# A change to a kernel

A Trainium2 kernel in raw Bass. Each change is traced through the code before it is run; then its result is given, and at the end why.

## The inputs

From the reference program:

~~~python
D_MODEL = 1024
BATCH = 1
SEQ = 512
DEPTH = 1
N_ATTN_HEADS = 8
HEAD_DIM = 64
ATTN_WIDTH = N_ATTN_HEADS * HEAD_DIM
N_CONV_GROUPS = 8
CONV_GROUP_DIM = 64
CONV_WIDTH = N_CONV_GROUPS * CONV_GROUP_DIM
CONV_KSIZE = 3
D_FF = 2816
Q_BLOCK = 128
N_SUBLAYERS = 3
N_MOD = 3
EPS = 1e-6
FFN_RES_WEIGHT = 0.5
MIX_IN_WIDTH = 3 * CONV_WIDTH + 3 * ATTN_WIDTH + 2 * D_MODEL
CHUNK = 64
PLE_DIM = 256
GMLP_GROUPS = 8
GMLP_GROUP_DIM = 128
GMLP_WIDTH = GMLP_GROUPS * GMLP_GROUP_DIM
GMLP_BLOCK = 128
FOX_HEADS = 16
FOX_HEAD_DIM = 64
FOX_WIDTH = FOX_HEADS * FOX_HEAD_DIM
CONV_WIDTH_2 = 3
N_BRANCH = 2
IN_COLS = 2 * GMLP_WIDTH + 3 * FOX_WIDTH + FOX_HEADS + N_BRANCH * D_MODEL
_drawn_inputs = setup_inputs
def setup_inputs(seed=0):
    out = dict(first_inputs(seed))
    for name, value in second_inputs(seed + 1).items():
        if name != "x":
            out[name + "_2"] = value
    return out
def setup_inputs(seed=0):
    import zlib
    import numpy as np
    out = dict(_drawn_inputs(seed))
    spreads = {}
    factors = {'norm1_g': 8.0,
     'norm2_g': 6.278,
     'b_merge': 8.0,
     'norm3_g': 45.82,
     'norm_mix_g_2': 4.313,
     'gmlp_ln_g_2': 8.0,
     'gmlp_ln_b_2': 8.0,
     'norm_ffn_g_2': 12.215,
     'conv_b_2': 12.459,
     'norm_ple_g_2': 200.0,
     'norm_final_g_2': 22.534,
     'gmlp_b_s_2': 3.014,
     'p_2': 8.0,
     'w_ple_2': 8.0,
     'w_ple_gate_2': 8.0}
    for name, (base, spread) in spreads.items():
        noise = np.random.default_rng([zlib.crc32(name.encode()), seed]).standard_normal(out[name].shape)
        drawn = base * np.exp(spread * noise) if base else spread * noise
        out[name] = __import__('jax').numpy.asarray(drawn.astype(out[name].dtype))
    for name, factor in factors.items():
        out[name] = (out[name] * factor).astype(out[name].dtype)
    return out
~~~

## The kernel

This version passes the check below. Parts that the changes do not touch are left out, as marked.

~~~python
from collections import deque
from contextlib import ExitStack
import numpy as np
from concourse import mybir
ACT = mybir.ActivationFunctionType
ALU = mybir.AluOpType
F32 = mybir.dt.float32
F32R = mybir.dt.float32r
BF16 = mybir.dt.bfloat16
P = 128
T = 512
D = 1024
ND = D // P
NFF = 22
HALF = NFF // 2
NB = T // P
EPS = 1e-6
# ... lines 18 to 24 stand in the diff
NVEC = 0
# ... lines 26 to 31 left out
    VEC[_name] = NVEC
# ... lines 33 to 35 left out
BOTH = (0, 1)
class Signal:
    def __init__(self, handle):
        self.handle, self.n, self.at = handle, 0, {}
    def inc(self, *keys, by=1):
        self.n += by
        for key in keys:
            assert self.at.get(key, self.n) == self.n, key
            self.at[key] = self.n
        return self.handle, by
# ... lines 46 to 50 left out
    def wait_ge(self, signal, key):
        if self.counting:
            return
        value = signal.at[key]
        if self.seen.get(id(signal), 0) < value:
            self.seen[id(signal)] = value
            self.engine.wait_ge(signal.handle, value)
# ... lines 58 to 69 left out
    def next(self):
        b = self.ids[self.i % len(self.ids)]
        self.i += 1
        return b
def halves_of(half):
    return BOTH if half is None else (half,)
def columns(half):
    return FULL if half is None else HALVES[half]
def chunks(name, n=ND, col=0):
    return [(k, name, col + P * k) for k in range(n)]
def mod_col(s, n, d):
# ... lines 81 to 91 stand in the diff
def weight_stream(io):
# ... lines 93 to 99 left out
    def some_ada():
        if left:
            ada(left.pop(0))
    def ffn_tiles(tag, w_gu, w_dn, first=0, between=lambda: None):
        for h in range(2):
            for m in range(HALF * h, HALF * (h + 1)):
# ... lines 106 to 112 stand in the diff
                between()
    first = deque(FIRST_COLS)
    for x in FIRST_STREAM:
        if x == "a":
            ada(first.popleft())
        elif x == "pt":
            weight(x, io["pt"])
        elif x[:3] == "ple":
# ... lines 121 to 131 stand in the diff
            some_ada()
# ... lines 133 to 168 left out
    out, due, done, last = [], float(skip), 0, 24 * n_tiles
    def matmul():
        nonlocal done
        if done and done % 24 == 0:
            out.append(("end", done // 24 - 1))
        if done < last:
            out.append(("mm", done))
        done += 1
# ... lines 177 to 231 left out
    out, later, when = [], deque(), {}
# ... lines 233 to 253 left out
    out, later = [], deque()
# ... lines 255 to 279 left out
def block_kernel(nc, io):
    ctx = ExitStack()
    base = (nc.sbuf_base + 63) // 64 * 64
    def sb(name, shape, dt, at):
        return nc.alloc_sbuf_tensor_at(name, shape, dt, offset=base + at)
# ... lines 285 to 292 stand in the diff
    def const(name, shape, dt):
        nonlocal cat
        n = 2 if dt == BF16 else 4
        for s in shape[1:]:
            n *= s
        t = sb(name, shape, dt, cat)
        cat += (n + 31) // 32 * 32
        return t
    vecs = const("vecs_t", [P, NVEC], F32)
# ... lines 302 to 304 left out
    gfold = const("gfold_t", [P, ND], F32)
    ident = const("ident_t", [P, P], F32)
    ident_b = const("ident_b", [P, P], BF16)
    mask_b = const("mask_b", [P, P], BF16)
    mask1_b = const("mask1_b", [P, P], BF16)
    ones = const("ones_t", [P, 1], F32)
# ... lines 311 to 316 stand in the diff
    inv2 = const("inv2_t", [P, NB], F32)
    b_f = const("b_f_t", [16, 1], F32)
# ... lines 319 to 325 left out
    late = cat
    negone = const("negone_t", [P, P], F32)
# ... lines 328 to 334 stand in the diff
    sq = [ar(f"sq{i}", [P, T], F32, 64 + 2 * i) for i in range(2)]
    sq2 = [ar(f"sqb{i}", [P, T], F32, 76 + 2 * i) for i in range(2)]
    ssq = [ar("ssq0", [P, T], F32, 68), ar("ssq1", [P, T], F32, 74)]
    u0 = [ar(f"u0_{i}", [P, T // 2], F32, 70 + i) for i in range(4)]
    ple_s = [ar(f"ple_s{i}", [P, ND // 2, T], F32, 56 + 14 * i) for i in range(2)]
    bs_all = ar("bs_all", [P, ND, P], F32, 56)
    ws_s = ar("ws_s", [P, ND, P], F32, 70)
# ... lines 342 to 349 stand in the diff
    act_lo = ar("act_lo", [P, HALF, T], F32R, 22)
# ... lines 351 to 399 left out
    bank = [ctx.enter_context(nc.psum_tensor(f"bank{i}", [P, T], F32)) for i in range(8)]
    ncs = nc.dram_tensor("ncs_scratch", [16, T], F32, kind="Internal").ap()
    ple_d = nc.dram_tensor("ple_scratch", [P, ND, T], F32, kind="Internal").ap()
    e_d = nc.dram_tensor("e_scratch", [P, ND, P], F32, kind="Internal").ap()
    signals = []
    def signal(name):
        signals.append(Signal(ctx.enter_context(nc.semaphore(name))))
        return signals[-1]
    def f32(ap):
        return ap.bitcast(F32)
    def vec(name, i):
        c = VEC[name] + i
        return vecs[:, c:c + 1]
    stream = weight_stream(io)
    names = [x[1] for x in stream if x[0] == "w"]
    split_index = {name: j for j, name in enumerate(names)}
# ... lines 416 to 428 stand in the diff
    raw_before, split_place, split_before = {}, {}, {}
# ... lines 430 to 453 left out
    def raw_landed(i):
        return s_raw[raw_place(i)]
    s_w_hi, s_w_lo, s_ada = signal("s_w_hi"), signal("s_w_lo"), signal("s_ada")
    s_vecs, s_c = signal("s_vecs"), signal("s_c")
    s_x = [signal(f"s_x{i}") for i in range(4)]
    s_ws_in, s_lnb_in, s_bs_in, s_bf_in = signal("s_ws_in"), signal("s_lnb_in"), signal("s_bs_in"), signal("s_bf_in")
    s_ple_out, s_ple_in, s_e_out, s_e_in = signal("s_ple_out"), signal("s_ple_in"), signal("s_e_out"), signal("s_e_in")
    s_ws2_in, s_ncs_out = signal("s_ws2_in"), signal("s_ncs_out")
    s_cum = [signal(f"s_cum{i}") for i in range(4)]
    s_result = signal("s_result")
    s_out = signal("s_out")
    BANK = {}
    s_const, s_ident, s_mask, s_tri = signal("s_const"), signal("s_ident"), signal("s_mask"), signal("s_tri")
    s_ws_mask, s_e = signal("s_ws_mask"), signal("s_e")
# ... lines 468 to 473 stand in the diff
    s_kl_zero = signal("s_kl_zero")
    s_v_act, s_v_dve = signal("s_v_act"), signal("s_v_dve")
# ... lines 476 to 487 left out
    def x_ready(stage, d):
        return (s_x[d // 2], 0) if stage == "n0" else (s_res, (stage, d, 0))
    def ssq_done(stage, d):
        return s_ssq_dve if stage == "n0" or d == ND - 1 else s_ssq_pool
# ... lines 492 to 500 left out
    ob_x = Operand(ob_hi, ob_lo, lambda k, h: (s_o_hi, ("b", k)), lambda k, h: (s_o_lo, ("b", k)))
# ... lines 502 to 507 stand in the diff
    mix2_scalar, scalar_when = mix2_scalar_order(mix2_events)
    mix2_vector = mix2_vector_order(mix2_events, scalar_when)
    A0, A1, A2, AO = 4, 5, 6, 7
    COL = {0: (A0, 0, 0), 1: (A1, 0, 512), 3: (A1, 384, 896), 2: (A2, 0, 1024)}
# ... lines 512 to 519 left out
        if stage in ("n1", "n3", "n5"):
# ... lines 521 to 524 left out
    first_tiles = {"n1": ("m12", "m16", "m13", "m17"), "n2": ("2g0", "2u0", "2g1", "2u1"),
                   "n3": ("n16", "n24", "n17", "n25"), "n4": ("3g0", "3u0", "3g1", "3u1"),
                   "n5": ("pg0", "pg1", "pg2", "pg3")}
    def conv_step(j):
        return divmod(3 * (j % 4) + 2 - j // 4, 3)
    def tensor_program(e, counting):
        q = Waits(e, counting)
        frees = {b: [] for b in range(8)}
        def open_bank(b):
            for s, key in frees[b]:
                q.wait_ge(s, key)
        def one(b, piece, part, x, half, start, stop, done=()):
# ... lines 537 to 549 left out
        def single(b, key, pieces, x, half=None, tail=0, used=()):
# ... lines 551 to 563 left out
        def some(gen, n):
            for _ in range(n):
                next(gen, None)
# ... lines 567 to 570 left out
            def chunk(k, half=None):
                for b, name in zip(bs, tiles):
                    for part in (0, 2, 1):
                        end = k == ND - 1 and part == 1
                        done = [(name, None), ("used", name)] if end and half != 0 else ()
                        one(b, (k, name, P * k), part, x, half, k == 0 and part == 0 and half != 1, end, done)
                if k == ND - 1 and half != 0:
                    for b, name in zip(bs, tiles):
                        BANK[name, None] = b
                        frees[b] = freed(name)
# ... lines 581 to 586 left out
        def natural(key, tiles, x, ids, freed):
# ... lines 588 to 591 left out
            for j, name in enumerate(tiles):
                for y in range(2):
                    k = 2 * j + y
                    for i, b in enumerate(bs):
                        for part in (0, 2, 1):
# ... lines 597 to 603 left out
                            if part == 1 and y == 1 and (i == NB - 1 or j == len(tiles) - 1):
                                done = [((key, i), None)] if j == len(tiles) - 1 else []
                                m.then_inc(*s_out.inc(*done, *([("used", name)] if i == NB - 1 else [])))
            for i, b in enumerate(bs):
                frees[b] = freed(i)
        def sums(stage, half, fold):
# ... lines 610 to 624 stand in the diff
            b = 6 + half
            q.wait_ge(s_ident, 0)
# ... lines 627 to 631 left out
        def boundary(stage, x, banks, freed, fold=False):
# ... lines 633 to 637 left out
            def second():
                for d, key, pieces, used in last:
                    b = banks.next()
# ... lines 641 to 661 stand in the diff
            for k in range(ND):
                chunk(k, 1)
        def ffn(tag, stage, x, banks, freed, beside=None):
# ... lines 665 to 710 left out
        def qk_freed(ph, base_q):
            def freed(name):
                j = int(name[1:])
# ... lines 714 to 755 stand in the diff
# ... lines 756 to 772 left out
        used = [BANK[n, None] for n in first_tiles["n1"]]
# ... lines 774 to 829 left out
        banks = Banks(range(4))
# ... lines 831 to 842 left out
        banks = Banks(range(8))
# ... lines 844 to 846 left out
        banks = Banks(range(6))
# ... lines 848 to 857 left out
        used = [BANK[n, None] for n in first_tiles["n3"]]
# ... lines 859 to 869 left out
        frees[b] = [(s_f, 0)]
# ... lines 871 to 914 left out
        banks = Banks(range(4))
# ... lines 916 to 945 left out
        banks = Banks(range(6))
# ... lines 947 to 972 left out
    def scalar_program(e, counting):
        q = Waits(e, counting)
        sq_prev = [[[[], []], [[], []]] for _ in range(2)]
        ssq_prev = [[], []]
        done = {"split": 0}
        def psum(key, half=None):
# ... lines 979 to 983 left out
        def split_hi():
            j = done["split"]
            name = names[j]
            i = stream_index[name]
            q.wait_ge(raw_landed(i), i)
            if split_before[name]:
                q.wait_ge(s_out, ("used", split_before[name]))
            e.activation(hi_of(name), raw_of(i), ACT.Copy).then_inc(*s_w_hi.inc(name))
            done["split"] = j + 1
# ... lines 993 to 995 left out
        def stat(stage, d, half=None, fold=False, pumped=None):
            c = columns(half)
            if pumped and d == ND - 2:
# ... lines 999 to 1005 stand in the diff
                    for s, key in ssq_prev[x]:
                        q.wait_ge(s, key)
                    e.activation(ssq[x][:, c], hres[:, d, c], ACT.Square, **kw).then_inc(*s_sq.inc(*keys))
                    continue
# ... lines 1010 to 1024 stand in the diff
        def u_high(stage, d, h, shift):
            q.wait_ge(s_u0, (stage, d, h))
            q.wait_ge(s_out, (u_used[stage], None))
            x, dst = u0[d % 4][:, :], u_hi[:, d, HALVES[h]]
            if shift is None:
                e.activation(dst, x, ACT.Copy).then_inc(*s_u_hi.inc((stage, d, h)))
            else:
                c = mod_col(shift, 0, d)
                q.wait_ge(s_ada, c)
                e.activation(dst, x, ACT.Identity, bias=mod[:, c:c + 1]).then_inc(*s_u_hi.inc((stage, d, h)))
        def boundary(stage, shift, fold=False):
            table(SQRT)
            last = last_tiles(stage)
# ... lines 1038 to 1051 stand in the diff
                if d == 3:
# ... lines 1053 to 1074 left out
        def ffn(tag, stage, glue, fold=False):
            for h in range(2):
                for m in range(HALF * h, HALF * (h + 1)):
                    glue(tag, m)
                    act_high(tag, m)
                    pump(f"{tag}u{max(m, first_pairs[tag] - 1)}")
                for d in range(ND - h):
                    name = f"{tag}d{h}{d}b"
                    if h:
                        stat(stage, d, fold=fold, pumped=name)
                    if h == 0 or d < ND - 2:
                        pump(name)
        def queries(ph, c, key, scale, ps=BOTH):
# ... lines 1088 to 1094 left out
        def keys(ph, c, key, ps=BOTH):
# ... lines 1096 to 1124 left out
        def last_dense(stage):
# ... lines 1126 to 1128 left out
            pump(f"{x}2")
# ... lines 1130 to 1147 stand in the diff
        def first_high(d):
            x, c, g = u0_full[d % 4][:, :], mod_col(0, 0, d), mod_col(0, 1, d)
            q.wait_ge(s_vecs, 0)
            q.wait_ge(s_ada, g)
            e.activation(gmul[:, d:d + 1], mod[:, g:g + 1], ACT.Identity, scale=vec("norm1_g", d),
                         bias=vec("norm1_g", d)).then_inc(*s_gain_act.inc(d))
            q.wait_ge(s_gain_act, d)
            q.wait_ge(s_u0, ("n0", d))
            q.wait_ge(s_ada, c)
# ... lines 1157 to 1182 stand in the diff
        boundary("n1", 1)
# ... lines 1184 to 1354 left out
        later = []
        def gate(d, half=None):
# ... lines 1357 to 1388 left out
    def vector_program(e, counting):
        q = Waits(e, counting)
        done = {"stream": 0}
        def psum(key, half=None):
# ... lines 1393 to 1405 left out
        def pump(name):
# ... lines 1407 to 1423 stand in the diff
                q.wait_ge(s_rt, (stage, half, "2"))
                e.reciprocal(inv2[:, c], rt2[:, c]).then_inc(*s_inv.inc((stage, half, "2")))
# ... lines 1426 to 1446 left out
        def boundary(stage, shift, gain, col, early, fold=False):
            last = last_tiles(stage)
            def u_up_to(k, h, n):
                for i in range(n, min(k + 1, ND) + 1):
                    if i < ND:
                        u_scaled(stage, i, h, gain)
                    if i:
                        u_low(stage, i - 1, h, shift)
# ... lines 1455 to 1470 stand in the diff
                n = u_up_to(k, 1, n)
# ... lines 1472 to 1484 left out
        def gain_of(s, d):
            c = mod_col(s, 1, d)
            q.wait_ge(s_ada, c)
            e.scalar_tensor_tensor(gmul[:, ND * s + d:ND * s + d + 1], mod[:, c:c + 1], 1.0, vec(f"norm{s + 1}_g", d),
                                   ALU.add, ALU.mult).then_inc(*s_gain.inc((s, d)))
        def gains(s):
# ... lines 1491 to 1497 stand in the diff
                q.wait_ge(s_ada, c + d)
            e.tensor_scalar(gres[:, ND * x:ND * (x + 1)], mod[:, c:c + ND], 0.5, None,
                            op0=ALU.mult).then_inc(*s_gain.inc(("half", x)))
            q.wait_ge(s_gain, ("half", x))
        def half_gate(x):
            return lambda d: gres[:, ND * x + d:ND * x + d + 1]
# ... lines 1504 to 1526 left out
        def act_low(tag, m):
            h, i = divmod(m, HALF)
            q.wait_ge(s_glu, (tag, m))
# ... lines 1530 to 1536 stand in the diff
                    act_low(tag, m)
# ... lines 1538 to 1542 left out
                for d in range(ND - h):
                    key = f"{tag}d{h}{d}"
                    if h == 0:
# ... lines 1546 to 1552 left out
                        i.then_inc(*s_res.inc((stage + "+", d)))
                    else:
# ... lines 1555 to 1563 stand in the diff
            for p in ps:
# ... lines 1565 to 1618 left out
        e.memset(ones[:, :], 1.0).then_inc(*s_const.inc("ones"))
# ... lines 1620 to 1625 stand in the diff
                q.wait_ge(s_u_lo, ("n0", d - 4))
            e.tensor_tensor(u0_full[d % 4][:, :], hres[:, d, :], bank[6][:, :], ALU.mult).then_inc(*s_u0.inc(("n0", d)))
        def first_low(d):
            q.wait_ge(s_u_hi, ("n0", d))
            e.tensor_tensor(u_lo[:, d, :], u0_full[d % 4][:, :], f32(u_hi[:, d, :]),
                            ALU.subtract).then_inc(*s_u_lo.inc(("n0", d)))
        def prepare_up_to(name):
# ... lines 1633 to 1667 stand in the diff
            e.memset(ws_s[64:128, :, 0:64], 0.0).then_inc(*s_ws_mask.inc(0))
        def constants():
            q.wait_ge(s_lnb_in, 0)
            q.wait_ge(s_bs_in, 0)
            for x in range(2):
                q.wait_ge(s_out, ("const", x))
                for i in range(4):
                    g = 4 * x + i
                    m = e.scalar_tensor_tensor(e_s[:, g, :], bank[6 + x][:, P * i:P * (i + 1)], lnb[:, g:g + 1],
# ... lines 1677 to 1685 stand in the diff
        pump("m17")
# ... lines 1687 to 1763 left out
        for d in range(ND):
# ... lines 1765 to 1776 stand in the diff
            for d in range(ND):
                c = HALVES[h]
                e.scalar_tensor_tensor(hres[:, d, c], hres[:, d, c], vec("final_g", d), bank[6 + h][:, 0:256], ALU.mult,
                                       ALU.mult).then_inc(*s_final.inc((d, h)))
# ... lines 1781 to 1891 left out
        later = []
        def gate(d, half=None):
# ... lines 1894 to 1937 left out
    def pool_program(e, counting):
        q = Waits(e, counting)
        def add_square(stage, d, half=None, fold=False):
# ... lines 1941 to 1973 left out
# ... lines 1974 to 1981 stand in the diff
        q.wait_ge(s_tri, "ones")
        e.affine_select(negtri[:, :], negtri[:, :], [[-1, P]], ALU.is_ge, 0.0, base=0,
                        channel_multiplier=1).then_inc(*s_tri.inc("tri"))
        q.wait_ge(s_tri, "tri")
        q.wait_ge(s_const, "negone")
# ... lines 1987 to 2043 left out
    def sync_program(e, counting):
        q = Waits(e, counting)
        done = {"load": 0}
        def load():
            i = done["load"]
            done["load"] = i + 1
            if raw_before[i] is not None:
                kind, name, _, _ = stream[raw_before[i]]
                if kind == "a":
# ... lines 2053 to 2068 stand in the diff
            load()
        for i in range(2):
            q.wait_ge(s_ple_out, i)
        e.dma_start(ws_s[:, :, :], io["ws"]).then_inc(*s_ws_in.inc(0, by=16))
        e.dma_start(bs_all[:, :, :].rearrange("p g c -> p (g c)"), io["b_s"].to_broadcast([P, D])).then_inc(*s_bs_in.inc(0, by=16))
        with nc.allow_non_contiguous_dma("one word of the norm's bias for each partition and group"):
            e.dma_start(lnb[:, :], io["ln_b"].rearrange("o (g c) -> c (o g)", c=P)).then_inc(*s_lnb_in.inc(0, by=16))
        e.dma_start(b_f[:, :], io["b_f"]).then_inc(*s_bf_in.inc(0, by=16))
        load_beyond(names[-1])
        for i in range(2):
            q.wait_ge(s_ple_out, i)
        q.wait_ge(s_a_hi, ("3", 1, HALF - 1))
        q.wait_ge(s_a_lo, ("3", 1, HALF - 1))
        e.dma_start(ple[:, :, :], ple_d).then_inc(*s_ple_in.inc(0, by=16))
        def store(half, d):
# ... lines 2084 to 2087 left out
        for half in BOTH:
# ... lines 2089 to 2130 left out
    vecs = np.concatenate([cols(i[name]) for name in VEC], axis=1)
# ... lines 2132 to 2137 left out
        "w_gu_1": tiles(i["ffn1_w_gu"][0]),
# ... lines 2139 to 2165 left out
    io = {k: nc.dram_tensor(f"in_{k}_dram", s, F32, kind="ExternalInput").ap() for k, s in shapes.items()}
# ... lines 2167 to 2176 left out
~~~

## The check

Each version is built for the chip and then run in the instruction-level simulator with its race detector on. The run must end, and the outputs must be finite and agree with the reference within bounds. A version can fail by a data race, a semaphore race, a deadlock, NaN or inf, wrong values, a read of memory that it has not written, or a refusal by the build. The simulator fills memory that was never written with NaN and refuses most reads of bytes that still belong to an earlier tile. The race detector takes semaphore waits and drains, with what follows from them, as order. Queue order serves between TensorE's matmuls and transposes, except in the row-tile case below; on another engine it does not order a compute instruction's write after an earlier compute instruction's read, whatever the distance. It also counts as data races, when nothing orders them, two engines on one PSUM bank and 32-partition quadrant, reads included; two matmuls from different row tiles of one tiling mode into one bank and quadrant; and two Pool instructions in which different Q7 cores both read or both write the same 16 partitions, the cores being counted from each operand's start partition. A wait on an engine's compute instruction covers its earlier compute instructions. Most reads of SBUF or PSUM bytes last written under another tensor's name are refused, padding included.

## Change 1, to the kernel above

~~~diff
--- before.py
+++ after.py
@@ -18,7 +18,7 @@
 KB = 1024
 SQRT, LOG_EXP, SILU = 3, 6, 18
 N_RAW = 4
-N_MORE = 8
+N_MORE = 9
 N_SPLIT = 6
 N_EARLY = 3
 VEC = {}
@@ -81,11 +81,10 @@
     return (3 * s + n) * ND + d
 FIRST_COLS = [mod_col(0, n, d) for d in range(ND) for n in (0, 1)]
 FIRST_OUTS = ("g0", "u0", "g1", "u1", "g2", "u2")
-FIRST_STREAM = ("pt", "ple0", "a", "a", "1g0", "1u0", "a", "a", "ple1", "a", "a", "1g1", "1u1", "a", "a", "1g2", "1u2",
-                "a", "a", "a", "a", "a", "a", "a", "a")
-FIRST_STEPS = ((0, 0), ("warm", 6), (0, 1), ("embed", 4), ("embed", 5), (0, 2), (1, 0), ("embed", 6),
-               (0, 3), (1, 1), (2, 0), ("embed", 7), (0, 4), (1, 2), (1, 3), (2, 1), (0, 5), (1, 4), (1, 5), (2, 2), (2, 3),
-               (0, 6), (1, 6), (2, 4), (2, 5), (0, 7), (1, 7), (2, 6), (2, 7))
+FIRST_STREAM = (("pt", "ple0", "a", "a", "ple1", "1g0", "1u0", "a", "a", "1g1", "1u1", "a", "a", "1g2", "1u2")
+                + 10 * ("a",) + ("1g3", "1u3"))
+FIRST_STEPS = ((0, 0), ("embed", 7), ("warm", 8), (0, 1), (1, 0), (1, 1), ("warm", 6), (2, 0), (2, 1),
+               *[(g, k) for k in range(2, 8) for g in range(3)])
 EARLY = {"pt": 0, "ple0": 1, "ple1": 2, "1g3": 0, "1u3": 1}
 MIX1 = (8, 4, 0, 14, 18, 9, 5, 1, 15, 19, 10, 6, 2, 11, 7, 3, 24, 25, 26, 27, 28, 29)
 MIX2 = (4, 18, 26, 19, 27, 5, 20, 28, 21, 29, 22, 30, 0, 23, 31, 1, 2, 3, 6, 7)
@@ -106,7 +105,7 @@
                 if m >= first:
                     weight(f"{tag}g{m}", io[w_gu][m])
                     weight(f"{tag}u{m}", io[w_gu][NFF + m])
-                between()
+                    between()
             for d in range(ND):
                 weight(f"{tag}d{h}{d}a", io[w_dn][d, h, :, 0:768], 768)
                 weight(f"{tag}d{h}{d}b", io[w_dn][d, h, :, 768:1408], 640)
@@ -121,11 +120,12 @@
             weight(x, io["w_ple"][int(x[3])])
         else:
             weight(x, io["w_gu_1"][(NFF if x[1] == "u" else 0) + int(x[2])])
-    ffn_tiles("1", "w_gu_1", "w_dn_1", first=3, between=some_ada)
+    ffn_tiles("1", "w_gu_1", "w_dn_1", first=4, between=some_ada)
     for j in (12, 16, 13, 17):
         weight(f"m{j}", io["w_mix"][j])
     for k in range(4):
         weight(f"mv{k}", io["w_mix_v"][k])
+        some_ada()
     for j in MIX1 + (30, 31):
         weight(f"m{j}", io["w_mix"][j])
         if not 12 <= j < 20:
@@ -285,8 +285,10 @@
     at = 0
     hres = sb("hres", [P, ND, T], F32, at); at += 16 * KB
     u_hi = sb("u_hi", [P, ND, T], F32R, at); at += 16 * KB
-    u_lo = sb("u_lo", [P, ND, T], F32R, at); at += 16 * KB
+    u_lo = sb("u_lo", [P, ND, T], F32R, at)
+    first_sq = sb("first_sq", [P, ND, T], F32, at); at += 16 * KB
     w_raw = [sb(f"w_raw{i}", [P, 1024], F32, at + 4 * KB * i) for i in range(N_RAW)]; at += 4 * KB * N_RAW
+    w_hi_at = at
     w_hi = [sb(f"w_hi{i}", [P, 1024], F32R, at + 4 * KB * i) for i in range(N_SPLIT)]; at += 4 * KB * N_SPLIT
     w_lo = [sb(f"w_lo{i}", [P, 1024], F32R, at + 4 * KB * i) for i in range(N_SPLIT)]; at += 4 * KB * N_SPLIT
     cat = at
@@ -311,6 +313,7 @@
     lnb = const("lnb_t", [P, ND], F32)
     eps = const("eps_t", [P, 1], F32)
     eps2 = const("eps2_t", [P, 1], F32)
+    sum_w = const("sum_w", [P, 4], F32)
     rt = const("rt_t", [P, NB], F32)
     inv = const("inv_t", [P, NB], F32)
     rt2 = const("rt2_t", [P, NB], F32)
@@ -328,7 +331,7 @@
     negtri_r = const("negtri_r", [P, P], F32R)
     negone_r = const("negone_r", [P, P], F32R)
     cact = const("cact_t", [P, D], F32)
-    arena = (cat + 63) // 64 * 64
+    arena = cat + (w_hi_at - cat) % 256
     assert base + arena + 86 * KB + 32 <= nc.sbuf_usable_end, base + arena + 86 * KB - nc.sbuf_usable_end
     def ar(name, shape, dt, kb):
         return sb(name, shape, dt, arena + int(kb * KB))
@@ -342,8 +345,10 @@
     e_s = ar("e_s", [P, ND, P], F32, 74)
     u0_full = [ar(f"u0f_{i}", [P, T], F32, 78 + 2 * i) for i in range(4)]
     negtri = ar("negtri_s", [P, P], F32, 68)
-    raw_more = [ar(f"raw_m{i}", [P, 1024], F32, 4 * i if i < 7 else 52) for i in range(N_MORE)]
-    raw_ffn = [ar(f"raw_f{i}", [P, 1024], F32, kb) for i, kb in enumerate((78, 82, 64, 60))]
+    raw_more = [ar(f"raw_m{i}", [P, 1024], F32, 4 * i if i < 7 else (52, 64)[i - 7]) for i in range(N_MORE)]
+    raw_ffn = [ar(f"raw_f{i}", [P, 1024], F32, kb) for i, kb in enumerate((60, 78, 82))]
+    c_row = ar("c_row", [1, D], F32, 70)
+    one_row = ar("one_row", [1, P], F32, 74)
     x_hi = [ar(f"x_hi{i}", [P, 1024], F32R, 28 + 8 * i) for i in range(N_EARLY)]
     x_lo = [ar(f"x_lo{i}", [P, 1024], F32R, 32 + 8 * i) for i in range(N_EARLY)]
     act_hi = ar("act_hi", [P, HALF, T], F32R, 0)
@@ -416,13 +421,14 @@
     stream_index = {x[1]: i for i, x in enumerate(stream)}
     size = {x[1]: x[3] for x in stream}
     raws = raw_more + w_raw + raw_ffn
+    wide = (9, 10, 11, 12, 8, 13, 14, 15)
     first_end = 2 * (N_MORE + N_RAW)
-    wide_end = first_end + (stream_index["1u21"] + 1 - first_end) // (2 * N_RAW) * 2 * N_RAW
+    wide_end = first_end + (stream_index["1u21"] + 1 - first_end) // len(wide) * len(wide)
     def raw_place(i):
         if i < first_end:
             return i % (N_MORE + N_RAW)
         if i < wide_end:
-            return N_MORE + (i - first_end) % (2 * N_RAW)
+            return wide[(i - first_end) % len(wide)]
         return N_MORE + (i - wide_end) % N_RAW
     def raw_of(i):
         return raws[raw_place(i)][:, 0:stream[i][3]]
@@ -468,6 +474,7 @@
     s_res, s_sq, s_ssq_pool, s_ssq_dve = signal("s_res"), signal("s_sq"), signal("s_ssq_pool"), signal("s_ssq_dve")
     s_rt, s_inv, s_u0, s_u_hi, s_u_lo = signal("s_rt"), signal("s_inv"), signal("s_u0"), signal("s_u_hi"), signal("s_u_lo")
     s_gain, s_gain_act, s_cact, s_embed = signal("s_gain"), signal("s_gain_act"), signal("s_cact"), signal("s_embed")
+    s_crow = signal("s_crow")
     s_silu, s_glu, s_conv, s_a_hi, s_a_lo = signal("s_silu"), signal("s_glu"), signal("s_conv"), signal("s_a_hi"), signal("s_a_lo")
     s_conv0 = signal("s_conv0")
     s_q_hi, s_q, s_k_hi, s_kl, s_k = signal("s_q_hi"), signal("s_q"), signal("s_k_hi"), signal("s_kl"), signal("s_k")
@@ -502,6 +509,8 @@
     ga_x = Operand(ga_hi, ga_lo, lambda k, h: (s_g_hi, k), lambda k, h: (s_g_lo, k))
     ma_x = Operand(ma_hi, ma_lo, lambda k, h: (s_m_hi, ("a", k)), lambda k, h: (s_m_lo, ("a", k)))
     mb_x = Operand(mb_hi, mb_lo, lambda k, h: (s_m_hi, ("b", k)), lambda k, h: (s_m_lo, ("b", k)))
+    direct = ("n1", "n3", "n5")
+    behind = {"n1": (18, 8), "n2": (30, 10), "n3": (20, 10), "n4": (30, 10), "n5": (18, 8)}
     u_used = {"n1": "1u21", "n2": "m39", "n3": "2u21", "n4": "ng15", "n5": "3u21"}
     first_pairs = {"1": 3, "2": 2, "3": 2}
     mix1_events, mix2_events, gating_events = mix1_order(), mix2_order(), gating_order()
@@ -610,15 +619,24 @@
             out = bank[6 + half]
             open_bank(6 + half)
             q.wait_ge(s_const, "eps")
-            group = [(ssq[0], ones, 0)]
+            last = sq[(ND - 1) % 2]
             if fold:
-                group += [(ssq[1], ones, 2), (ssq[0], eps, 2)]
-            for x in range(2 if fold else 1):
-                q.wait_ge(ssq_done(stage, ND - 1), (stage, x, ND - 1, half))
+                q.wait_ge(s_const, "sum_w")
+                group = [(ssq[0], sum_w[:, 0:2], 0), (ssq[1], ones[:, :], 1), (last, sum_w[:, 2:4], 0)]
+            elif stage in direct:
+                group = [(ssq[0], ones[:, :], 0), (last, ones[:, :], 0)]
+            else:
+                group = [(ssq[0], ones[:, :], 0)]
+            if stage in direct:
+                for x in range(2 if fold else 1):
+                    q.wait_ge(s_ssq_pool, (stage, x, ND - 2, half))
+                q.wait_ge(s_sq, (stage, 0, ND - 1, half))
+            else:
+                q.wait_ge(s_ssq_dve, (stage, 0, ND - 1, half))
             for i in range(2):
-                c = 256 * half + P * i
+                c, o = 256 * half + P * i, 256 + (2 if fold else 1) * i
                 for j, (t, w, col) in enumerate(group):
-                    m = e.matmul(out[:, 256 + col + i:257 + col + i], t[:, c:c + P], w[:, :],
+                    m = e.matmul(out[:, o + col:o + col + w.shape[1]], t[:, c:c + P], w,
                                  start=i == 0 and j == 0, stop=True, skip_group_check=True)
             m.then_inc(*s_out.inc(("sum", stage, half)))
         def spread(key, half, col, start):
@@ -641,21 +659,20 @@
                     yield from single(b, key, pieces, x, 1, used=used)
                     frees[b] = [(s_res, (stage, d, 1))]
             gen = second()
-            some(gen, sum(3 * len(p) for _, _, p, _ in last) - 21)
+            some(gen, sum(3 * len(p) for _, _, p, _ in last) - behind[stage][0])
             sums(stage, 0, fold)
-            some(gen, 8)
+            some(gen, behind[stage][1])
             q.wait_ge(s_inv, (stage, 0))
             spread(("inv", stage, 0), 0, inv2 if fold else inv, False)
             drain(gen)
             chunk = outer(first_tiles[stage], normed(stage), banks, freed)
-            chunk(0, 0)
-            chunk(1, 0)
+            for k in range(4):
+                chunk(k, 0)
             sums(stage, 1, fold)
-            chunk(2, 0)
-            chunk(3, 0)
+            chunk(4, 0)
             q.wait_ge(s_inv, (stage, 1))
             spread(("inv", stage, 1), 1, inv2 if fold else inv, False)
-            for k in range(4, ND):
+            for k in range(5, ND):
                 chunk(k, 0)
             for h in BOTH:
                 frees[6 + h] = [(s_u0, (stage, ND - 1, h))]
@@ -714,42 +731,52 @@
                 return [(s_q if j < base_q + 4 * (1 + (ph == "b")) else s_kl, (ph, j % (4 if ph == "a" else 8), 1))]
             return freed
         banks = Banks(range(6))
-        def warm(n):
-            open_bank(7)
+        def warm(n, b):
+            open_bank(b)
             q.wait_ge(s_ident, 0)
             for _ in range(n):
-                e.matmul(bank[7][:, 0:P], ident[:, :], ident[:, :], start=True, stop=True, skip_group_check=True)
+                e.matmul(bank[b][:, 0:P], ident[:, :], ident[:, :], start=True, stop=True, skip_group_check=True)
         def embed(d):
-            b = banks.next() if d < 4 else 7
+            b = banks.next() if d < 7 else 7
             name = f"ple{d // 4}"
             drain(single(b, ("emb", d), chunks(name, 2, 256 * (d % 4)), pt_x,
                          used={3: ("ple0",), 7: ("ple1", "pt")}.get(d, ())))
             frees[b] = [(s_embed, d)]
-        warm(14)
-        for d in range(4):
-            embed(d)
-        warm(4)
-        q.wait_ge(s_const, "eps")
-        q.wait_ge(s_ssq_dve, ("n0", 0, ND - 1, 0))
-        for i in range(NB):
-            m = e.matmul(bank[7][:, i:i + 1], ssq[0][:, P * i:P * (i + 1)], ones[:, :], start=i == 0, stop=True,
+        warm(16, 5)
+        q.wait_ge(s_const, "row")
+        q.wait_ge(s_crow, 0)
+        for x in range(2):
+            m = e.matmul(bank[6 + x][:, :], one_row[:, :], c_row[:, T * x:T * (x + 1)], start=True, stop=True,
                          skip_group_check=True)
+            frees[6 + x] = [(s_cact, x)]
+        m.then_inc(*s_out.inc(("c", None)))
+        warm(12, 5)
+        embed(0)
+        embed(1)
+        open_bank(7)
+        for k in range(0, ND, 2):
+            q.wait_ge(s_ssq_dve, ("n0", k))
+            for i in range(NB):
+                m = e.matmul(bank[7][:, i:i + 1], first_sq[:, k, P * i:P * (i + 1)], ones[:, :], start=k == 0 and i == 0,
+                             stop=True, skip_group_check=True)
         m.then_inc(*s_out.inc(("sum", "n0", 1)))
         frees[7] = [(s_rt, ("n0", 0))]
-        q.wait_ge(s_ident, 0)
+        embed(2)
+        open_bank(6)
         q.wait_ge(s_inv, ("n0", 0))
         for i in range(NB):
             m = e.matmul(bank[6][:, P * i:P * (i + 1)], inv[:, i:i + 1].to_broadcast([P, P]), ident[:, :],
                          start=i == 0, stop=True, skip_group_check=True)
         m.then_inc(*s_out.inc(("inv", "n0", 0)))
         frees[6] = [(s_u0, ("n0", ND - 1))]
-        warm(10)
+        for d in (3, 4, 5, 6):
+            embed(d)
         def first_group(g):
             return outer(["1" + x for x in FIRST_OUTS[2 * g:2 * g + 2]], first_u, banks, glu_freed("1"))
         groups = []
         for g, i in FIRST_STEPS:
             if g == "warm":
-                warm(i)
+                warm(i, 7)
             elif g == "embed":
                 embed(i)
             else:
@@ -999,7 +1026,7 @@
                 pump(pumped)
             for h in halves_of(half):
                 q.wait_ge(*x_ready(stage, d) if stage == "n0" else (s_res, (stage, d, h)))
-            for x in range(2 if fold else 1):
+            for x in range(2 if fold and d < ND - 1 else 1):
                 kw = {"scale": vec("final_g", d)} if x else {}
                 keys = [(stage, x, d, h) for h in halves_of(half)]
                 if d == 0:
@@ -1010,15 +1037,18 @@
                 for h in halves_of(half):
                     for s, key in sq_prev[x][d % 2][h]:
                         q.wait_ge(s, key)
-                    sq_prev[x][d % 2][h] = [(ssq_done(stage, d), (stage, x, d, h))]
+                    if d == ND - 1 and stage in direct:
+                        sq_prev[x][d % 2][h] = [(s_out, ("sum", stage, h))]
+                    else:
+                        sq_prev[x][d % 2][h] = [(ssq_done(stage, d), (stage, x, d, h))]
                 e.activation((sq, sq2)[x][d % 2][:, c], hres[:, d, c], ACT.Square, **kw).then_inc(*s_sq.inc(*keys))
         def inverse(stage, half, fold=False):
             b, c = 6 + half, slice(2 * half, 2 * half + 2)
             q.wait_ge(s_out, ("sum", stage, half))
             if fold:
-                e.activation(rt2[:, c], bank[b][:, 258:260], ACT.Sqrt, scale=1.0 / D,
+                e.activation(rt2[:, c], bank[b][:, 257:260:2], ACT.Sqrt, scale=1.0 / D,
                              bias=eps2[:, :]).then_inc(*s_rt.inc((stage, half, "2")))
-            e.activation(rt[:, c], bank[b][:, 256:258], ACT.Sqrt, scale=1.0 / D,
+            e.activation(rt[:, c], bank[b][:, 256:260:2] if fold else bank[b][:, 256:258], ACT.Sqrt, scale=1.0 / D,
                          bias=eps[:, :]).then_inc(*s_rt.inc((stage, half)))
             for x in range(2 if fold else 1):
                 ssq_prev[x] = [(s_out, ("sum", stage, half))]
@@ -1038,14 +1068,13 @@
             for d, *_ in last:
                 stat(stage, d, 0, fold)
             inverse(stage, 0, fold)
-            u_high(stage, 0, 0, shift)
-            u_high(stage, 1, 0, shift)
+            for d in range(5):
+                u_high(stage, d, 0, shift)
             for d, *_ in last:
                 stat(stage, d, 1, fold)
-            u_high(stage, 2, 0, shift)
-            u_high(stage, 3, 0, shift)
+            u_high(stage, 5, 0, shift)
             inverse(stage, 1, fold)
-            for d in range(4, ND):
+            for d in range(6, ND):
                 u_high(stage, d, 0, shift)
             for d in range(ND):
                 u_high(stage, d, 1, shift)
@@ -1130,18 +1159,25 @@
             for d in range(3, 6):
                 stat(stage, d)
                 pump(f"{x}{d}")
+        e.dma_start(c_row[:, :], io["c"]).then_inc(*s_c.inc(0, by=16))
         e.dma_start(vecs[:, :], io["vecs"]).then_inc(*s_vecs.inc(0, by=16))
         table(SILU)
+        q.wait_ge(s_c, 0)
+        e.activation(c_row[:, :], c_row[:, :], ACT.Silu).then_inc(*s_crow.inc(0))
+        def first_square(d):
+            q.wait_ge(*x_ready("n0", d))
+            e.activation(first_sq[:, d, :], hres[:, d, :], ACT.Square).then_inc(*s_sq.inc(("n0", d)))
         split_hi()
         split_hi()
-        q.wait_ge(s_c, 0)
-        e.activation(cact[:, :], cact[:, :], ACT.Silu).then_inc(*s_cact.inc(0))
+        first_square(0)
+        first_square(1)
         table(SQRT)
-        for d in range(ND):
-            stat("n0", d)
+        for d in range(2, ND):
+            first_square(d)
+        split_hi()
+        q.wait_ge(s_const, "eps")
         q.wait_ge(s_out, ("sum", "n0", 1))
         e.activation(rt[:, :], bank[7][:, 0:NB], ACT.Sqrt, scale=1.0 / D, bias=eps[:, :]).then_inc(*s_rt.inc(("n0", 0)))
-        ssq_prev[0] = [(s_out, ("sum", "n0", 1))]
         def embed(d):
             q.wait_ge(s_out, (("emb", d), None))
             e.activation(ple_s[d // 4][:, d % 4, :], psum(("emb", d))[:, :], ACT.Copy).then_inc(*s_embed.inc(d))
@@ -1157,26 +1193,30 @@
             e.activation(x, x, ACT.Identity, scale=gmul[:, d:d + 1], bias=mod[:, c:c + 1]).then_inc(*s_u_hi.inc(("n0+", d)))
             q.wait_ge(s_u_hi, ("n0+", d))
             e.activation(u_hi[:, d, :], x, ACT.Copy).then_inc(*s_u_hi.inc(("n0", d)))
-        for d in range(4):
-            embed(d)
+        split_hi()
+        embed(0)
         split_hi()
         first_high(0)
+        embed(1)
+        embed(2)
+        embed(3)
         split_hi()
         split_hi()
         first_high(1)
-        split_hi()
         embed(4)
-        first_high(2)
-        split_hi()
         embed(5)
         split_hi()
-        first_high(3)
         split_hi()
         embed(6)
+        first_high(2)
+        first_high(3)
+        embed(7)
         first_high(4)
-        embed(7)
-        for d in range(5, ND):
-            first_high(d)
+        first_high(5)
+        split_hi()
+        first_high(6)
+        split_hi()
+        first_high(7)
         q.wait_ge(s_tri, 1)
         ffn("1", "n1", swiglu)
         q.wait_ge(s_e_out, 0)
@@ -1407,17 +1447,15 @@
             while done["stream"] < stream_end(name):
                 prepare()
         def add_square(stage, d, half=None, fold=False):
-            if d == 0 or (stage != "n0" and d < ND - 1):
+            if d == 0 or (stage != "n0" and d < ND - 1) or stage in direct:
                 return
             c = columns(half)
-            for x in range(2 if fold else 1):
-                keys = [(stage, x, d, h) for h in halves_of(half)]
-                for h in halves_of(half):
-                    q.wait_ge(s_sq, (stage, x, d, h))
-                    if d > 1:
-                        q.wait_ge(ssq_done(stage, d - 1), (stage, x, d - 1, h))
-                e.tensor_tensor(ssq[x][:, c], ssq[x][:, c], (sq, sq2)[x][d % 2][:, c],
-                                ALU.add).then_inc(*s_ssq_dve.inc(*keys))
+            for h in halves_of(half):
+                q.wait_ge(s_sq, (stage, 0, d, h))
+                if d > 1:
+                    q.wait_ge(ssq_done(stage, d - 1), (stage, 0, d - 1, h))
+            e.tensor_tensor(ssq[0][:, c], ssq[0][:, c], sq[d % 2][:, c],
+                            ALU.add).then_inc(*s_ssq_dve.inc(*[(stage, 0, d, h) for h in halves_of(half)]))
         def invert(stage, half, fold=False):
             c = slice(2 * half, 2 * half + 2)
             if fold:
@@ -1455,16 +1493,17 @@
                 return max(n, min(k + 1, ND) + 1)
             for d, key, _, _ in last:
                 residual(stage, d, key, 0, col, early)
-                add_square(stage, d, 0, fold)
+                add_square(stage, d, 0)
             invert(stage, 0, fold)
-            n = u_up_to(0, 0, 0)
+            n = u_up_to(3, 0, 0)
             for d, key, _, _ in last:
                 residual(stage, d, key, 1, col, early)
-                add_square(stage, d, 1, fold)
-            n = u_up_to(2, 0, n)
+            n = u_up_to(4, 0, n)
+            for d, *_ in last:
+                add_square(stage, d, 1)
+            n = u_up_to(5, 0, n)
             invert(stage, 1, fold)
-            n = u_up_to(4, 0, n)
-            for k in range(4, ND):
+            for k in range(6, ND):
                 n = u_up_to(k, 0, n)
             n = 0
             for k in range(ND):
@@ -1491,7 +1530,15 @@
             for d in range(ND):
                 gain_of(s, d)
             q.wait_ge(s_gain, (s, ND - 1))
+        def gain(s):
             return lambda d: gmul[:, ND * s + d:ND * s + d + 1]
+        def small():
+            gains(1)
+            e.tensor_tensor(gfold[:, :], vecs[:, VEC["final_g"]:VEC["final_g"] + ND],
+                            vecs[:, VEC["norm_mix_g_2"]:VEC["norm_mix_g_2"] + ND], ALU.mult).then_inc(*s_gain.inc("fold"))
+            g = vec("final_g", ND - 1)
+            e.scalar_tensor_tensor(sum_w[:, 3:4], g, g, eps[:, :], ALU.mult, ALU.add).then_inc(*s_const.inc("sum_w"))
+            q.wait_ge(s_gain, "fold")
         def gate_half(s, x):
             c = mod_col(s, 2, 0)
             for d in range(ND):
@@ -1530,7 +1577,7 @@
             q.wait_ge(s_a_hi, (tag, h, i))
             e.tensor_tensor(act_lo[:, i, :], ff_a[m % 3][:, :], f32(act_hi[:, i, :]),
                             ALU.subtract).then_inc(*s_a_lo.inc((tag, h, i)))
-        def ffn(tag, stage, glue, before, col, half=None, fold=False, beside=None):
+        def ffn(tag, stage, glue, before, col, half=None, beside=None, later=None):
             for h in range(2):
                 for m in range(HALF * h, HALF * (h + 1)):
                     glue(tag, m)
@@ -1555,9 +1602,11 @@
                         residual(stage, d, key, None, col, lambda d, _: (s_res, (stage + "+", d)))
                         if d == ND - 2:
                             pump(key + "b")
-                        add_square(stage, d, fold=fold)
+                        add_square(stage, d)
                     if h == 0 or d < ND - 2:
                         pump(key + "b")
+                    if h and d == 2 and later:
+                        later()
         def queries(ph, c, key, scale, ps=BOTH):
             s = c % 2
             q.wait_ge(s_q_hi, (ph, c, 1))
@@ -1620,6 +1669,9 @@
         e.memset(negone[:, :], -1.0).then_inc(*s_const.inc("negone"))
         e.memset(eps2[:, :], EPS * EPS).then_inc(*s_const.inc("eps2"))
         e.memset(eps[:, :], EPS).then_inc(*s_const.inc("eps"))
+        e.memset(one_row[:, :], 1.0).then_inc(*s_const.inc("row"))
+        for i, x in enumerate((1.0, EPS, 1.0)):
+            e.memset(sum_w[:, i:i + 1], x).then_inc(*s_const.inc(("sum_w", i)))
         def first_normed(d):
             q.wait_ge(s_out, ("inv", "n0", 0))
             if d >= 4:
@@ -1633,35 +1685,34 @@
             while done["stream"] <= stream_index[name]:
                 prepare()
         prepare_up_to("ple0")
-        for d in range(ND):
-            add_square("n0", d)
-        q.wait_ge(s_cact, 0)
+        for x in range(2):
+            q.wait_ge(s_out, ("c", None))
+            e.tensor_copy(cact[:, T * x:T * (x + 1)], bank[6 + x][:, :]).then_inc(*s_cact.inc(x))
+        for d in range(0, ND, 2):
+            a, b = first_sq[:, d, :], first_sq[:, d + 1, :]
+            q.wait_ge(s_sq, ("n0", d + 1))
+            e.tensor_tensor(a, a, b, ALU.add).then_inc(*s_ssq_dve.inc(("n0", d)))
+        q.wait_ge(s_cact, 1)
         q.wait_ge(s_vecs, 0)
-        prepare_up_to(mod_col(0, 0, 0))
+        prepare_up_to(mod_col(0, 1, 0))
         q.wait_ge(s_rt, ("n0", 0))
         e.reciprocal(inv[:, :], rt[:, :]).then_inc(*s_inv.inc(("n0", 0)))
-        prepare_up_to(mod_col(0, 1, 0))
+        prepare_up_to("ple1")
         first_normed(0)
-        prepare_up_to("1g0")
+        prepare_up_to(mod_col(0, 0, 1))
         first_low(0)
         prepare_up_to(mod_col(0, 1, 1))
         first_normed(1)
-        prepare_up_to("ple1")
+        prepare_up_to("1u1")
         first_low(1)
         prepare_up_to(mod_col(0, 1, 2))
         first_normed(2)
-        prepare_up_to("1g1")
+        prepare_up_to(mod_col(0, 0, 3))
         first_low(2)
         prepare_up_to(mod_col(0, 1, 3))
-        first_normed(3)
-        prepare_up_to("1g2")
-        first_low(3)
-        first_normed(4)
-        for d in range(4, ND):
-            prepare_up_to(mod_col(0, 1, d))
-            if d < ND - 1:
-                first_normed(d + 1)
-                prepare_up_to(mod_col(0, 0, d + 1))
+        for d in range(3, ND):
+            first_normed(d)
+            prepare_up_to(mod_col(0, 1, d + 1) if d < ND - 1 else "1u3")
             first_low(d)
         def constant_mask():
             q.wait_ge(s_ws_in, 0)
@@ -1677,9 +1728,9 @@
                                                bs_all[:, g, :], ALU.mult, ALU.add)
                 m.then_inc(*s_e.inc(x))
         ffn("1", "n1", swiglu, lambda d, h: x_ready("n0", d), half_gate(0), half=(0, 0),
-            beside={5: constant_mask, 8: constants})
+            beside={5: constant_mask, 8: constants}, later=small)
         q.wait_ge(s_e_out, 0)
-        boundary("n1", 1, gains(1), half_gate(0), lambda d, h: (s_res, ("n1+", d)))
+        boundary("n1", 1, gain(1), half_gate(0), lambda d, h: (s_res, ("n1+", d)))
         for c in range(2):
             queries("a", c, f"m{12 + c}", 0.125)
             keys("a", c, f"m{16 + c}")
@@ -1765,12 +1816,10 @@
             q.wait_ge(s_ada, mod_col(1, 2, d))
         def mix_gate(d):
             return mod[:, mod_col(1, 2, d):mod_col(1, 2, d) + 1]
+        gains(2)
         last_dense("n2", mix_gate, lambda d, h: (s_res, ("n1", d, h or 0)))
-        boundary("n2", 2, gains(2), mix_gate, lambda d, h: (s_res, ("n1", d, h)))
-        ffn("2", "n3", swiglu, lambda d, h: (s_res, ("n2", d, h)), half_gate(1), half=(2, 1), fold=True)
-        e.tensor_tensor(gfold[:, :], vecs[:, VEC["final_g"]:VEC["final_g"] + ND],
-                        vecs[:, VEC["norm_mix_g_2"]:VEC["norm_mix_g_2"] + ND], ALU.mult).then_inc(*s_gain.inc("fold"))
-        q.wait_ge(s_gain, "fold")
+        boundary("n2", 2, gain(2), mix_gate, lambda d, h: (s_res, ("n1", d, h)))
+        ffn("2", "n3", swiglu, lambda d, h: (s_res, ("n2", d, h)), half_gate(1), half=(2, 1))
         boundary("n3", None, lambda d: gfold[:, d:d + 1], half_gate(1), lambda d, h: (s_res, ("n3+", d)), fold=True)
         def final(h):
             q.wait_ge(s_out, ("inv3", h))
@@ -1974,8 +2023,8 @@
         q.wait_ge(s_mask, "zero1")
         e.affine_select(mask1_b[:, :], mask1_b[:, :], [[1, P]], ALU.is_gt, -1e30, base=0,
                         channel_multiplier=-1).then_inc(*s_mask.inc(1))
+        q.wait_ge(s_ada, FIRST_COLS[9])
         q.wait_ge(s_embed, ND - 1)
-        q.wait_ge(s_u_lo, ("n0", ND - 1))
         for i in range(2):
             e.dma_start(ple_d[:, 4 * i:4 * i + 4, :], ple_s[i][:, :, :]).then_inc(*s_ple_out.inc(i, by=16))
         e.memset(negtri[:, :], -1.0).then_inc(*s_tri.inc("ones"))
@@ -2053,16 +2102,15 @@
                     q.wait_ge(s_ada, name)
                 else:
                     q.wait_ge(s_w_lo, name)
-            elif i >= first_end:
+            elif raw_place(i) >= N_MORE + N_RAW:
+                q.wait_ge(s_ple_out, 0)
                 q.wait_ge(s_u_lo, ("n0", ND - 1))
-                q.wait_ge(s_ple_out, 1)
             e.dma_start(raw_of(i), stream[i][2]).then_inc(*raw_landed(i).inc(i, by=16))
         def load_beyond(name):
             while done["load"] < min(stream_end(name) + N_RAW, len(stream)):
                 load()
         load()
         load()
-        e.dma_start(cact[:, :], io["c"].to_broadcast([P, D])).then_inc(*s_c.inc(0, by=16))
         for i in range(4):
             e.dma_start(hres[:, 2 * i:2 * i + 2, :], io["xt"][:, 2 * i:2 * i + 2, :]).then_inc(*s_x[i].inc(0, by=16))
         while done["load"] <= stream_index["1u6"]:
~~~

### Trace

1. The diff in order.
 - N_MORE 9; the raw buffers are regrouped (raw_more[8] at 64 KB, raw_ffn at 60, 78, 82), with a `wide` table.
 - FIRST_STREAM and FIRST_STEPS are reordered. Four `some_ada` calls move from the first FFN tiles to the `mv` loop.
 - `first_sq` lies over `u_lo`. `sum_w`, `c_row` (70 KB) and `one_row` (74 KB) are new, as is semaphore `s_crow`. The arena start is realigned.
 - Sums: in n1, n3 and n5 the last square goes straight to TensorE, and the columns are interleaved when folding. The boundary order changes on PE, ACT and DVE.
 - Start: `c` is broadcast by matmuls into banks 6 and 7. Embeds use banks 0-5, then 0, then 7. Warm takes a bank.
 - `small()` and `gains(2)` run earlier. The waits of the pool's ple DMAs and of sync's loads change.

2. Stream by hand: 0 pt, 1 ple0, 2-3 a, 4 ple1, 5-6 1g0/1u0, 7-8 a, 9-10 1g1/1u1, 11-12 a, 13-14 1g2/1u2, 15-24 a, 25 1g3, 26 1u3. The count of a is 2+2+2+10 = 16, which equals len(FIRST_COLS). first_end = 26. Item 26 goes to place 9, 27-29 to 10-12, 30 to 8, and 31-33 to 13-15. The number of buffers stays 9+4+3 = 16.

3. Does dropping the wait for place 8 expose bytes? Place 8 is 64-68 KB. `ple_s` holds 56-64 and 70-78, and `u0_full` holds 78-86, so nothing meets it. Places 13-15 cover 60-64 and 78-86. They wait for `s_ple_out` 0 and `s_u_lo` ("n0", 7), which cover exactly `ple_s[0]` and `u0_full`. `sq` shares 64-68, but its first write now comes in n1, after outputs whose matmuls consumed 1u21. The loads of raw 8 end before then.

4. Activations over raw_more: `act_hi[:, 0]` at 0-2 KB lies over item 13 (1g2). Its split is consumed by steps (2, k), and (2,6) precedes (0,7). The a items up to 24 are consumed before `first_high(7)`, which step (0,7) needs. This closes. x_hi[0] at 28 KB (1g3) meets `act_lo` only at i = 3, after pair 3.

5. `c_row`: ACT loads it, waits `s_c`, applies Silu and increments `s_crow`. DVE memsets `one_row`, "row". PE waits for both and writes banks 6 and 7 from partition 0, K = 1, 512 fp32 columns each, one bank. DVE copies after `s_out` ("c", None). PE reopens bank 7 on `s_cact` 1 and bank 6 on `s_cact` 0. `ple_s[1]` overwrites 70-78 in embed(4) onward, after s_out for emb 4, which PE issues later. The Trainium skill's TensorE page says matmuls complete in program order, so the reads are over.

6. `first_sq` over `u_lo`: ACT writes squares; DVE waits ("n0", d+1) and adds pairs in place; PE waits for each pair and reads. In bank 7 only k = 0, i = 0 has start, so columns 1-3 find clear bits and overwrite, and later k add. That matches the Trainium skill's PSUM rule. `first_low(0)` writes u_lo after DVE waited for the inverse spread, which follows those reads. Readers of `u_lo` see bytes written as u_lo.

7. Can the start deadlock? ACT splits: pt, ple0, ple1, 1g0, 1u0, 1g1, 1u1, 1g2, 1u2, 1g3, 1u3, which is 11 calls.
 - DVE before first_low(0) needs 1g0 and 1u0 high; ACT makes both before first_high(0).
 - DVE before first_low(2) needs 1g2 and 1u2; both precede embed(6) and first_high(2).
 - first_high(3) needs first_normed(3), which follows first_low(2); this is ready.
 - embed(7) on ACT needs PE's embed(7), issued after (0,0), which of the u chunks needs only u 0. Warm(8, 7) then waits for it, and nothing ACT needs sits behind that warm.
 - 1g3 waits for pt used, marked in embed(7), already passed. DVE's last trip prepares 1u3 before first_low(7), and ACT splits 1u3 before first_high(7). This closes.
 - Embed(6) takes bank 0 and waits `s_embed` 0. Groups get banks (1,2), (3,4), (5,0) with embed frees.

8. Pool: dropping `s_u_lo` lets the memset of `negtri` at 68 KB run earlier. `ssq[0]` was its neighbour in n0 and no longer is used there. ACT's later write of ssq[0] follows its wait for s_tri 1. What that key covers is in a left-out line.

9. Is `small()` too early, so that DVE waits for its own ada? It runs after h = 1, d = 2. By then at least 18 + 8 + 2 = 28 columns beyond the first 16 are in the stream. (0,2), (1,0) and (1,1) are 24 columns. The order of `left` is in left-out lines; the natural one fits. The total of calls is 18+16+4+20 = 58 against 56 needed. `gains(2)` runs after the MIX1 weights, where all have passed.

10. DVE reads `eps` it wrote itself. ACT waits ("eps") before the n0 Sqrt and DVE waits `s_rt` ("n0", 0), so the memset is ordered. PE waits "sum_w" before using column 3. The three memsets precede it on the same semaphore.

11. Fold arithmetic: weights (1, EPS) on ssq0, 1 on ssq1 into column 1, (1, g²+EPS) on the last square. Column 0 gives Σx², column 1 gives Σg²x² + EPS·Σx². For i = 0, 1 the columns are 256-257 and 258-259. ACT reads 256, 258 and 257, 259. Only the first matmul starts, so i = 1 overwrites and then adds.

12. Direct stages: PE waits pool (x, 6) for each x and `s_sq` (0, 7). sq[1] is reused only after s_out "sum" through `sq_prev`. DVE no longer adds there, and ACT makes no sq2 for d = 7; both agree with `group`.

13. Boundary: DVE u_up_to(3,0,0) runs i = 0..4, scaling 4 after low 0 and giving low 3, which needs ACT's high 3. ACT makes 0-4 before the half-1 stats. Residual half 1 needs PE's drain, placed before chunk(0,0). Then i = 5 gives low 4, add_square runs, and i = 6 gives low 5, needing high 5, which ACT issues before inverse 1. PE's sums(1) needs chunks 0-3 and the squares, both reachable. Trips 7 and 8 finish. In n2 and n4, fewer half-1 matmuls precede the spread than before (20 behind against 13), so no bank wait is added. n1, n3 and n5 have one last tile.

14. Space: one 32-byte constant and an alignment of at most 224 bytes are added. NVEC is left out, so the total cannot be formed.

15. Forecast: no fault was found. The riskiest access is `first_low` writing over `first_sq`, closed by `q.wait_ge(s_out, ("inv", "n0", 0))`. Remaining doubt lies in the order of `left`, the space assert and the pool's omitted lines. The version should pass.

Verdict before the run: it passes the check (chance of passing: 82 in 100).

### Result

The version failed with a semaphore race.

~~~text
SemaphoreRace: SP (I-291) waits for semaphore $129 s_ple_out >= 16, which can be met by Pool (I-19004) (incremented it to 16) and also by Pool (I-19005) (incremented it to 32): on hardware the wait may pass after either.
~~~

## Trying a fix

SP waits in `load()` for `s_ple_out` key 0, which is count 16. Pool issues both `ple_d` stores in one loop with no wait between them, and each adds 16 on the same semaphore. I-19004 makes the count 16 and I-19005 makes it 32. Neither is ordered before the other, and the second is ordered neither after SP's wait nor after the first increment, so 16 does not say that `ple_s[0]` has been read. The change's line `q.wait_ge(s_ple_out, 0)` sets this off; the old line waited for key 1, and step 3 trusted key 0. The repair needs the full 32. The later `for i in range(2)` waits name key 0 too, but SP's record of 32 already skips them, as before. Splitting the semaphore would touch more lines.

~~~diff
--- before.py
+++ after.py
@@ -2104,5 +2104,5 @@
                     q.wait_ge(s_w_lo, name)
             elif raw_place(i) >= N_MORE + N_RAW:
-                q.wait_ge(s_ple_out, 0)
+                q.wait_ge(s_ple_out, 1)
                 q.wait_ge(s_u_lo, ("n0", ND - 1))
             e.dma_start(raw_of(i), stream[i][2]).then_inc(*raw_landed(i).inc(i, by=16))
~~~

SP now waits only for 32, which needs both stores, and item 31 at place 13 reaches this wait before the `ws` load. The later waits for keys 0 and 1 emit nothing. No deadlock is added: Pool issues the second store straight after the first, with no dependence on SP's blocked loads. Space and semaphore counts stay as they were. The remaining doubt is a second fault of this large change in left-out lines. Chance of passing: 84 in 100.

The patched version passed the check.

The pass confirms that 32, the sum of both stores, closes the race; the patched version was not run on a chip. The patch cures the fault. Place 13 overlies only `ple_s[0]`, so its load now also waits for the store of `ple_s[1]`, which its bytes do not need. A semaphore for each store would let the load wait for the first store alone.

## Why change 1 failed

For DMAs in flight on one semaphore, a wait for at least a count is sound only if any increment that it did not count is ordered after the wait, or after the increments that it counted. The rule is the race detector's; `Signal.inc` and `value = signal.at[key]` supply the counts. Before the change, sync waited for key 1, the total of both stores, so nothing was left uncounted.

A chip could be harmed. The Trainium skill's DMA page says that engine completions of two DMAs in flight on one semaphore mix, so the lower count may come partly from store 1. The load into place 13 (60-64 KB) could then overwrite `ple_s[0]` (56-64 KB) while store 0 still reads it. The following `s_u_lo` wait does not order that store. Damage on a chip: not run.

The trace in hindsight. Step 3 went wrong. It said the waits "cover exactly `ple_s[0]` and `u0_full`", taking key 0 for completion of store 0 without computing its value or counting who else increments `s_ple_out`. The removed wait for key 1 also hid the later loops' key 0, because `self.seen` already held the higher count. After the change key 0 was the first to be waited for.

Step 8 visited the pool's part but looked only at the dropped `s_u_lo`, not at the two stores. It also called `ssq[0]` a neighbour of `negtri`, though both start at 68 KB and overlap. Step 15 then named `first_low` over `first_sq` as the riskiest access, though the altered semaphore threshold was riskier.

Step 4 was also wrong that `x_hi[0]` meets `act_lo` only at i = 3: its 28-32 KB cover i = 3 and i = 4. This had no part in the failure.

The other counts recheck: 11 splits, 58 calls, and place 8 for item 30. Step 13's "one last tile" was stated without a quoted line; `for d in range(ND - h)` makes it likely. The patched version restores key 1 at the one changed wait and leaves the later loops alone.

To carry over. When a change lowers a wait on a semaphore that several DMAs or instructions raise, compute the new value. Then check that every increment it does not count is ordered after the wait, or after the increments it counts. Check too whether the old, higher wait had caused later lower ones to be skipped.
